# A change to a kernel

A Trainium2 kernel in Tile. Each change is traced through the code before it is run; then its result is given, and at the end why.

## The inputs

From the reference program:

~~~python
D_MODEL = 2048
BATCH = 1
SEQ = 256
DEPTH = 2
HEAD_DIM = 64
GROUP_WIDTH = D_MODEL // 4
MIX_WIDTH = 4 * GROUP_WIDTH
H_A = GROUP_WIDTH // HEAD_DIM
H_B = GROUP_WIDTH // HEAD_DIM
H_C = GROUP_WIDTH // HEAD_DIM
DIFF_HALF = HEAD_DIM
DIFF_VDIM = 2 * DIFF_HALF
H_D = GROUP_WIDTH // DIFF_VDIM
W_LORA = max(32, int(round(D_MODEL ** 0.5 * 1.8 / 32)) * 32)
A_LORA = max(32, int(round(D_MODEL ** 0.5 * 1.8 / 32)) * 32)
V_LORA = max(32, int(round(D_MODEL ** 0.5 * 1.3 / 32)) * 32)
G_LORA = max(32, int(round(D_MODEL ** 0.8 / 32)) * 32)
N_A_COLS = 3 * GROUP_WIDTH + W_LORA + A_LORA + G_LORA
N_IN = N_A_COLS + 9 * GROUP_WIDTH
A_SPLITS = [GROUP_WIDTH, 2 * GROUP_WIDTH, 3 * GROUP_WIDTH,
            3 * GROUP_WIDTH + W_LORA, 3 * GROUP_WIDTH + W_LORA + A_LORA]
D_FF = ((8 * D_MODEL + 3 * 256 - 1) // (3 * 256)) * 256
DILATIONS = ((128, 1), (512, 4), (2048, 16))
BLOCK = 128
NUM_BUCKETS = 32
MAX_DISTANCE = 2048
NORM_EPS = 1e-6
RWKV_LN_EPS = 64e-5
~~~

The reference program's inputs, by name, type and shape:

~~~text
x: float32 [1, 256, 2048]
c: float32 [1, 2048]
w_ada: float32 [2, 2048, 12288]
b_ada: float32 [2, 12288]
norm_gain: float32 [2, 2, 2048]
w_in: float32 [2, 2048, 6784]
w_out: float32 [2, 2048, 2048]
rel_bias: float32 [32, 12]
rwkv_mu: float32 [2, 2176]
rwkv_w0: float32 [2, 512]
rwkv_w_up: float32 [2, 96, 512]
rwkv_a0: float32 [2, 512]
rwkv_a_up: float32 [2, 96, 512]
rwkv_g_up: float32 [2, 448, 512]
rwkv_k_k: float32 [2, 512]
rwkv_k_a: float32 [2, 512]
rwkv_r_k: float32 [2, 8, 64]
rwkv_ln_w: float32 [2, 512]
rwkv_ln_b: float32 [2, 512]
vres_down: float32 [1, 2048, 64]
vres_mu: float32 [1, 64]
vres_up: float32 [1, 64, 512]
vres_bias: float32 [1, 512]
diff_lambda: float32 [2, 4, 64]
diff_subln: float32 [2, 128]
ffn_w13: float32 [2, 2048, 11264]
ffn_w2: float32 [2, 5632, 2048]
final_gain: float32 [2048]
~~~

## The kernel

This version passes the check below. Parts that the changes do not touch are left out, as marked.

~~~python
import itertools
import math
from collections import deque
from contextlib import ExitStack
import concourse.bass as bass
from concourse import mybir
F32 = mybir.dt.float32
F32R = mybir.dt.float32r
AF = mybir.ActivationFunctionType
ALU = mybir.AluOpType
PSUM = bass.MemoryType.PSUM
D, S, L = 2048, 256, 2
# ... lines 13 to 18 left out
DECAY = math.exp(-0.5)
# ... lines 20 to 22 left out
GROUPS = "BCD"
PLAIN = ((0, 1, 2), ())
_w = [[4 + 4 * "BCD".index(g) + i for i in range(4)] for g in GROUPS]
# ... lines 26 to 30 left out
def weight_plan():
    plan = []
    count = itertools.count()
    def put(src, l, groups, ks, nk=None, beside=False, whole=False):
        out = []
        for j, (name, cols) in enumerate(groups):
            n = sum(c for _, c in cols)
            k = nk or max(i for i in (2, 4, 8) if i * n <= 1024)
            i = next(count)
            out.append([dict(src=src, l=l, name=name, quad=i, k0=k0, nk=k, cols=cols, n=n, whole=j in whole if isinstance(whole, tuple) else whole)
                        for k0 in ks if k0 % k == 0])
        for g in zip(*out) if beside else out:
            plan.extend(g)
    for l in range(L):
# ... lines 45 to 66 left out
        for g in (outs[:2], outs[2:]):
            for i, part in enumerate(WO[:2]):
                put("w_out", l, g, part, whole=i in PLAIN[l])
        put("w_out", l, outs, WO[2], whole=2 in PLAIN[l])
        f0 = 0
        for c in CHUNKS:
            fs = [(f"f{p}", [(p * 128, 256), (DFF + p * 128, 256)]) for p in range(f0, f0 + c, 2)]
            if f0 == 0:
                put("w13", l, fs[:4], allk, beside=True)
                fs = fs[4:]
            put("w13", l, fs, allk)
            put("w2", l, [(f"p{q}", [(q * 512, 512)]) for q in range(4)], range(f0, f0 + c))
            f0 += c
    units, off, i = [], 0, 0
    while i < len(plan):
        m = i
        w = 0
        while m < len(plan) and plan[m]["whole"] == plan[i]["whole"] and w + plan[m]["nk"] * plan[m]["n"] <= (1024 if plan[i]["whole"] else UNIT):
            plan[m].update(unit=len(units), at=w)
            w += plan[m]["nk"] * plan[m]["n"]
            m += 1
        units.append((off, w, i, m))
# ... lines 89 to 91 left out
def vec_plan():
    names, n = {}, 0
    for name, w in (("b_ada", 96 * L), ("gain", 32 * L), ("final", 16), ("mu", 18 * L), ("w0", 4 * L), ("a0", 4 * L),
                    ("k_k", 4 * L), ("k_a", 4 * L), ("r_k", 4 * L), ("ln_w", 4 * L), ("ln_b", 4 * L),
                    ("vb", 4 * L), ("subln", L)):
        names[name] = n
        n += w
    return names, n
# ... lines 100 to 106 stand in the diff
NCONST = _n
def const_table():
    import numpy as np
    c = np.zeros((128, NCONST), np.float32)
    def put(name, a):
        o, w = CONST[name]
        c[:a.shape[0], o:o + a.shape[1]] = a
# ... lines 114 to 123 stand in the diff
    hs = np.zeros((128, 4, 8), np.float32)
    for j in range(4):
        for e in range(2):
            hs[64 * e:64 * e + 64, j, 2 * j + e] = 1.0
    put("hsel", hs.reshape(128, 32))
    hb = np.zeros((8, 4, 128), np.float32)
    for j in range(4):
        for e in range(2):
            hb[2 * j + e, j, 64 * e:64 * e + 64] = 1.0
    put("hbc", hb.reshape(8, 512))
    d = 255 - np.arange(384)
    dd = np.maximum(d, 0)
    large = 16 + (np.log(np.maximum(dd, 1).astype(np.float32) / np.float32(16)) / np.float32(math.log(128))
                  * np.float32(16)).astype(np.int32)
    b = np.where(dd < 16, dd, np.minimum(large, 31))
    put("onehot", (np.arange(32)[:, None] == b[None, :]).astype(np.float32))
# ... lines 140 to 142 left out
    mc = np.where(cnt > 0, np.log(np.maximum(cnt, 1)), NEG)
    md = np.where(d >= 0, 0.0, NEG)
    put("bmask", np.stack([mc] * 8 + [md] * 4).astype(np.float32))
# ... lines 146 to 155 left out
TABLES = {AF.Silu: 0, AF.Sqrt: 1, AF.Tanh: 2, AF.Exp: 2, AF.Sigmoid: 3}
# ... lines 157 to 171 left out
class Kern:
    def __init__(self, tc, nc, I, out, ctx, cfg):
        self.tc, self.I, self.out, self.cfg = tc, I, out, cfg
# ... lines 175 to 183 left out
        en = ctx.enter_context
        self.fix = en(tc.tile_pool(name="fix", bufs=1))
        self.heap = en(tc.tile_pool(name="heap", bufs=1))
        self.ps = en(tc.tile_pool(name="ps", bufs=1, space=PSUM))
        self.dr = en(tc.tile_pool(name="dr", bufs=1, space=bass.MemoryType.DRAM))
        self.uid = 0
        self.plan, self.units, _ = weight_plan()
# ... lines 191 to 195 left out
        self.width = cfg.get("width", 3)
        self.pfree = 4
        self.waiting = []
# ... lines 199 to 204 left out
    def name(self, s):
        self.uid += 1
        return f"{s}{self.uid}"
    def spend(self, e, op, a):
        out = a[0]
        n = free_size(out)
        if op == "dma_start":
# ... lines 212 to 216 left out
            if self.cur is not None:
# ... lines 218 to 234 left out
        elif e == "scalar":
            c = 100 + 0.833 * n
            table = TABLES.get(a[2])
            if table is not None and table != self.table:
# ... lines 239 to 243 left out
        s = max(self.clock[e], now)
        if self.cur is not None and e != "tensor":
            s = max(s, self.cur.made + self.cfg.get("lat", 120))
        self.clock[e] = s + c
        if self.cur is not None:
            self.cur.ready = max(self.cur.ready, s + c + self.margin)
            self.cur.made = s + c
# ... lines 251 to 259 stand in the diff
        return self.ps.tile([128, 512], F32, tag="m", name=self.name(n), bufs=4)
    def bank(self, n=1):
        me = self.cur
        self.waiting.append(me)
        while self.pfree < n or any(w.prio < me.prio for w in self.waiting):
            yield
        self.waiting.remove(me)
        self.pfree -= n
        t = [self.P() for _ in range(n)]
        return t[0] if n == 1 else t
    def drop(self, n=1):
        self.pfree += n
    def Q(self):
        t = self.ps.tile([128, 2, 512], F32, tag="q", name=self.name("q"), bufs=2)
# ... lines 274 to 276 left out
    def small(self, w, n="s"):
        return self.heap.tile([128, 16], F32, tag="sm", name=self.name(n), bufs=24)[:, :w]
    def C(self, name):
        o, w = CONST[name]
        return self.consts[:, o:o + w]
# ... lines 282 to 284 left out
    def load_unit(self):
        off, n, i, _ = self.units[self.next_dma]
        if self.plan[i]["whole"]:
            t = self.fix.tile([128, 1024], F32, tag=("hi", "lo")[i % 2], name=self.name("whole"), bufs=NCV)
        else:
            t = self.fix.tile([128, UNIT], F32, tag="raw", name=self.name("raw"), bufs=NRAW)
        w = self.I["wst"]
        src = bass.AP(tensor=w.tensor, offset=w.offset + off, ap=[[n, 128], [1, n]])
# ... lines 293 to 331 left out
            raw = self.heap.tile([128, 1024], F32, tag="ada", name=self.name("ar"), bufs=self.cfg.get("nada", 3))[:]
# ... lines 333 to 353 left out
        if which in (1, 4):
# ... lines 355 to 365 left out
    def ada_next(self):
        if not self.ada_in:
            self.ada_fetch()
        l, w, t, n, raw, _ = self.ada_in.popleft()
# ... lines 370 to 407 left out
        while self.jobs and sum(j.share for j in self.active if j.prio == 5) + self.jobs[0].share <= self.width:
# ... lines 409 to 416 left out
    def add(self, g, prio=5, share=1.0):
        j = Job(g, self.clock["tensor"], prio, share)
        if prio < 5:
            self.active.append(j)
            self.active.sort(key=lambda x: x.prio)
        else:
            self.jobs.append(j)
    def now(self, g):
        self.add(g, 0)
    def par(self, gens, width):
        me, act, q = self.cur, [], deque(gens)
# ... lines 428 to 443 left out
    def quad(self, name, hs, mode, first=None, acc=None, last=True, tail=0,
# ... lines 445 to 463 left out
        for h in range(h0, hN - tail):
# ... lines 465 to 468 left out
            for kk in range(u["nk"]):
# ... lines 470 to 473 left out
                st = h == h0 and kk == 0 and not acc
                en = h == hN - 1 and kk == u["nk"] - 1 and last
                np = 3 if lo is not None else 1
                for p in range(np):
                    w, x = ((hi, xh), (hi, xl), (lo, xh))[p] if np == 3 else (hi, hs[kt][2])
                    if mode == "ch":
                        for c, cw in enumerate(widths):
                            nc.tensor.matmul(q[c // 2][:cw, (c % 2) * 256:(c % 2) * 256 + 256],
                                             w[:, kk * n + c * 128:kk * n + c * 128 + cw], x[:, :],
                                             start=st and p == 0 and c % 2 == 0, stop=en and p == np - 1,
                                             skip_group_check=True)
# ... lines 485 to 494 left out
        if tail:
# ... lines 496 to 504 left out
            for c0 in range(0, 4, g):
                for i, (hi, lo, rdy) in enumerate(got):
                    self.clock["tensor"] = max(self.clock["tensor"], rdy)
                    u = self.plan[hN - tail + i]
                    for kk in range(u["nk"]):
                        x = hs[u["k0"] + kk]
                        parts = ((hi, x[0]), (hi, x[1]), (lo, x[0])) if lo is not None else ((hi, x[2]),)
                        for p, (w, y) in enumerate(parts):
                            for c in range(c0, c0 + g):
                                nc.tensor.matmul(q[c // 2][:, (c % 2) * 256:(c % 2) * 256 + 256],
# ... lines 515 to 517 left out
                                                 skip_group_check=True)
# ... lines 519 to 534 left out
        kt, w, i, raw = self.fly.popleft()
# ... lines 536 to 625 left out
    def beside(self, names, hs, step, done, mode="ch"):
# ... lines 627 to 650 left out
    def square(self, kt):
        sq = self.T(n="sq")
# ... lines 653 to 660 left out
    def make_h(self, l, s, rstd, whole=False):
        nc = self.nc
        hs = {}
        sc, sh = l * 96 + (16 if s == 0 else 64), l * 96 + (0 if s == 0 else 48)
        pend = []
        def begin(kt):
# ... lines 667 to 674 left out
            pend.append((kt, u, hi))
        def end():
            kt, u, hi = pend.pop(0)
            lo = self.T(F32R, "hl")
            if whole:
                nc.vector.tensor_tensor(lo[:], u[:], hi[:].bitcast(F32), ALU.subtract)
                hs[kt] = (hi, lo, u)
                return
            nc.vector.scalar_tensor_tensor(lo[:], u[:], self.mod[:, sh + kt:sh + kt + 1], hi[:].bitcast(F32), ALU.add,
                                           ALU.subtract)
            hs[kt] = (hi, lo)
        state = [0]
        def produce(upto, more=2):
            upto = min(KT - 1, upto)
            while len(hs) <= upto:
                while state[0] < KT and state[0] <= len(hs) + more:
# ... lines 691 to 693 left out
        return hs, produce, begin, end
    def shift_evac(self, ps, mucol, rows=128):
        nc = self.nc
        t = self.T(n="sh")
        om = self.omu[:rows, mucol:mucol + 1]
        mu = self.vecs[:rows, VEC["mu"] + mucol:VEC["mu"] + mucol + 1]
        nc.scalar.activation(t[:rows], ps[:rows, 0:256], AF.Identity, scale=om)
        nc.vector.scalar_tensor_tensor(t[:rows, 1:256], ps[:rows, 0:255], mu, t[:rows, 1:256], ALU.mult, ALU.add)
        return t
    def split(self, src, dsts):
        self.nc.scalar.activation(dsts[0], src, AF.Copy)
        self.nc.vector.tensor_tensor(dsts[1], src, dsts[0].bitcast(F32), ALU.subtract)
    def rw_head_pair(self, l, j, A, R):
        nc = self.nc
# ... lines 708 to 714 stand in the diff
        p, p2 = yield from self.bank(2)
        nc.tensor.matmul(p[:, 0:256], up[0][0:96, js], lo[0][0:96, :], start=True, stop=True)
# ... lines 717 to 785 stand in the diff
            for s, m in enumerate((bh, kh, v[j])):
                nc.tensor.transpose(pt[:, s * 128:s * 128 + 128], m[:, hf * 128:hf * 128 + 128], C("ident"))
# ... lines 788 to 794 stand in the diff
        v = A["v"]
        uv = self.T2(n="upv")
        nc.gpsimd.dma_start(uv[0:64, :], self.I["vup"][l - 1])
        yield
        for j in range(4):
            p = yield from self.bank()
            nc.tensor.matmul(p[:, 0:256], uv[0:64, j * 128:j * 128 + 128], A["lo"][5][0:64, :], start=True, stop=True)
# ... lines 802 to 808 stand in the diff
            tt(d[:], d[:], v[j][:], ALU.subtract)
            tt(g[:], g[:], d[:], ALU.mult)
            tt(v[j][:], v[j][:], g[:], ALU.add)
            R["v_ok"][j] = True
            yield
    def rwkv(self, l, A):
        nc = self.nc
        C = self.C
        tt, stt = nc.vector.tensor_tensor, nc.vector.scalar_tensor_tensor
        lo, k, v = A["lo"], A["k"], A["v"]
        def v4(name, j):
            return self.V(name, l * 4 + j)
        up = []
        for i in range(5):
            t = self.T2(n="up")
            (nc.gpsimd if l else nc.sync).dma_start(t[:], self.I["ups"][l, i])
            up.append(t)
        hbc = self.T2(n="hbc")
        (nc.gpsimd if l else nc.sync).dma_start(hbc[0:8, :], self.I["consts"][0:8, CONST["hbc"][0]:CONST["hbc"][0] + 512])
        while len(lo) < 5 + (l > 0):
            yield
        nc.scalar.activation(lo[0][0:96, :], lo[0][0:96, :], AF.Tanh)
        for i in range(5):
            p0 = 96 if i < 2 else 0
            nc.scalar.activation(lo[i][p0:128, :], lo[i][p0:128, :], AF.Sigmoid)
        while len(k) < 4:
            yield
        sqs = []
        for j in range(4):
            sq = self.T(n="ksq")
            nc.scalar.activation(sq[:], k[j][:], AF.Square, scale=v4("k_k", j))
            sqs.append(sq)
        yield
        pss = yield from self.bank()
        for j in range(4):
            nc.tensor.matmul(pss[0:8, 0:256], C("hsel")[:, j * 8:j * 8 + 8], sqs[j][:], start=j == 0, stop=j == 3)
        n8 = self.T(n="n8")
        nc.vector.tensor_scalar(n8[0:8, :], pss[0:8, 0:256], 1e-24, None, ALU.max)
        self.drop()
        nc.scalar.activation(n8[0:8, :], n8[0:8, :], AF.Sqrt)
        nc.vector.reciprocal(n8[0:8, :], n8[0:8, :])
        yield
# ... lines 851 to 875 stand in the diff
            m, nn = 31 - j, j // 2 + 1
            AT = at[j // 16][:].rearrange("p (j t) -> p j t", t=32)[:, j % 16:j % 16 + 1, j + 1:32]
            t3 = tmps[:, j % 2 * 256:j % 2 * 256 + nn * m].rearrange("p (n t) -> p n t", t=m)
            tt(t3, AT.to_broadcast([128, nn, m]), X3[:, 0:nn, j:j + 1].to_broadcast([128, nn, m]), ALU.mult)
            tt(X3[:, 0:nn, j + 1:32], X3[:, 0:nn, j + 1:32], t3, ALU.add)
            if j % self.cfg.get("iy", 5) == self.cfg.get("iy", 5) - 1:
                self.cur.ready = self.cur.made - self.cfg.get("ir", 0)
                yield
# ... lines 884 to 971 stand in the diff
        nc = self.nc
        lo, up = A["lo"], R["up"]
        for j in range(4):
            js = slice(j * 128, j * 128 + 128)
            p = yield from self.bank()
            for i in range(5):
                p0 = 96 if i < 2 else 0
                nc.tensor.matmul(p[:, 0:256], up[i][p0:128, js], lo[i][p0:128, :], start=i == 0, stop=i == 4)
# ... lines 980 to 995 stand in the diff
        yield
        pt = yield from self.bank()
        for j in range(4):
            nc.tensor.transpose(pt[:, j * 128:j * 128 + 128], yc[:, j * 128:j * 128 + 128], self.C("ident"))
        if hf == 0:
            R["yo"] = [self.T(n="yo") for _ in range(4)]
        for j in range(4):
# ... lines 1003 to 1016 stand in the diff
                self.ys[j] = R["yo"][j]
    def scores(self, G, j, pss):
        q, k = G["q"][j], G["k"][j]
        for a0, a1, n in ((0, 128, 128), (128, 256, 256)):
            for e in range(2):
                es = slice(64 * e, 64 * e + 64)
                self.nc.tensor.matmul(pss[e][:, a0:a0 + n], q[es, a0:a1], k[es, 0:n], start=True, stop=True)
    def transposed(self, att3):
        pt = yield from self.bank()
        for b in range(3):
            self.nc.tensor.transpose(pt[:, b * 128:b * 128 + 128], att3[:, b, :], self.C("ident"))
        return pt
    def A3(self, n):
        return self.T2(n=n)[:, 0:384]
    def attend(self, G, j, att, base):
        nc = self.nc
        aTs = []
        for e in range(2):
            pt = yield from self.transposed(att[e])
            aT = self.A3("aT")
            nc.scalar.activation(aT[:], pt[:, 0:384], AF.Copy)
            self.drop()
            aTs.append(aT)
            yield
        o = yield from self.bank()
        for b, (a0, a1, o0) in enumerate(((0, 256, 0), (256, 384, 128))):
            for e, aT in enumerate(aTs):
                es = slice(64 * e, 64 * e + 64)
                vs = slice((2 * j + e) * 64, (2 * j + e) * 64 + 64)
                nc.tensor.matmul(o[es, o0:256], G["v"][b][:, vs], aT[:, a0:a1], start=b == 0, stop=b == 1)
        y = self.T(n="y")
        nc.scalar.activation(y[:], o[:, 0:256], AF.Copy)
        self.drop()
        self.ys[base + j] = y
    def stick(self, G, j):
        nc = self.nc
        C = self.C
# ... lines 1054 to 1076 left out
            nc.vector.tensor_tensor_scan(om[:, ::-1], om[:, ::-1], C("sent")[:, ::-1], 1.0, ALU.mult, ALU.add)
# ... lines 1078 to 1086 left out
    def softmax_parts(self, pss, bts):
        nc = self.nc
        es, ms, ss = [], [], []
        for ps, bt in zip(pss, bts):
# ... lines 1091 to 1125 left out
    def diff(self, l, G, h):
        nc = self.nc
        bt = self.load_bias(8 + h)
# ... lines 1129 to 1148 left out
        sq, ss = self.T(n="osq"), self.small(2, "oss")
# ... lines 1150 to 1152 left out
        nc.scalar.activation(ss, ss, AF.Sqrt, bias=self.eps[:, 2:3], scale=1.0 / 128)
        yield
        nc.vector.reciprocal(ss, ss)
        on = self.T(n="on")
# ... lines 1157 to 1163 left out
            nc.tensor.transpose(po[:, b * 128:b * 128 + 128], on[:, b * 128:b * 128 + 128], self.C("ident"))
# ... lines 1165 to 1168 left out
    def setup(self):
        nc, fix, I = self.nc, self.fix, self.I
# ... lines 1171 to 1192 left out
        for _ in range(2):
# ... lines 1194 to 1196 left out
        for i in range(4):
# ... lines 1198 to 1205 left out
            for kt in range(4 * i, 4 * i + 4):
                sq = self.square(kt)
# ... lines 1208 to 1211 left out
        st = self.P("st")
# ... lines 1213 to 1217 left out
        for _ in range(4):
# ... lines 1219 to 1221 left out
        nc, fix, I = self.nc, self.fix, self.I
        nc.sync.dma_start(self.consts[:], I["consts"][:, 0:CONST["onehot"][0]])
        self.omu = fix.tile([128, 18 * L], F32, name="omu")
        nc.vector.tensor_scalar(self.omu[:], self.V("mu", 0, 18 * L), -1.0, 1.0, ALU.mult, ALU.add)
        self.oka = fix.tile([128, 4 * L], F32, name="oka")
        nc.vector.tensor_scalar(self.oka[:], self.V("k_a", 0, 4 * L), -1.0, 1.0, ALU.mult, ALU.add)
    def setup2(self):
        nc, fix, I = self.nc, self.fix, self.I
        self.subl = fix.tile([128, L], F32, name="subl")
        self.lam = fix.tile([128, L], F32, name="lam")
        for l in range(L):
# ... lines 1233 to 1237 left out
            pr, s2 = self.T(n="lp"), self.small(2)
            p3 = pr[:, 0:128].rearrange("p (a n) -> p a n", a=2)
# ... lines 1240 to 1257 left out
        scr = self.dr.tile([12, 384], F32, name="bscr")
# ... lines 1259 to 1264 left out
    def layer(self, l, rstd):
        nc = self.nc
        cfg = self.cfg
        self.ys = {}
        self.width = self.cfg.get("width", 3)
        hs, prod, hbegin, hend = self.make_h(l, 0, rstd, l == 0)
# ... lines 1271 to 1279 left out
        A = dict(lo=[], k=[], r=[], v=[])
# ... lines 1281 to 1298 left out
        else:
# ... lines 1300 to 1304 left out
            q = self.quad("k", hs, "ch")
            self.now(ev(q, "k", 6))
            q = self.quad("r", hs, "ch")
            self.now(ev(q, "r", 10))
            q = self.quad("v", hs, "ch")
            self.now(ev(q, "v", 14))
        for g in GROUPS:
            G = dict(q=[], k=[], v=[], aT={})
            def evq(q, key, sc, G, sp=None):
                for c in range(4):
                    t = self.T(n="qk")
                    s = slice((c % 2) * 256, (c % 2) * 256 + 256)
                    if sp:
                        nc.vector.scalar_tensor_tensor(t[:], q[c // 2][:, s], sc, sp[c // 2][:, s], ALU.mult, ALU.add)
                    else:
                        nc.scalar.activation(t[:], q[c // 2][:, s], AF.Copy, scale=sc)
                    G[key].append(t)
                    if c % 2:
                        yield
            def evv(q, G, g, sp=None):
                for hf in range(2):
                    t = self.T2(n="v")
                    if sp:
                        nc.vector.tensor_tensor(t[:], q[hf], sp[hf][:], ALU.add)
                    else:
                        nc.scalar.activation(t[:], q[hf], AF.Copy)
                    G["v"].append(t)
                    yield
                if g == "B":
                    for j in range(4):
                        self.add(self.stick(G, j), share=2.0)
                elif g == "C":
                    for j in range(4):
                        self.add(self.dilated(l, G, j), share=1.5)
                else:
                    self.width = self.cfg.get("dw", 3)
                    for h in range(4):
                        self.add(self.diff(l, G, h))
            q = self.quad("q" + g, hs, "ch")
            self.now(evq(q, "q", 0.125, G, spill.pop("q" + g, None)))
            q = self.quad("k" + g, hs, "ch")
            self.now(evq(q, "k", 1.0, G, spill.pop("k" + g, None)))
            q = self.quad("v" + g, hs, "tok")
            self.now(evv(q, G, g, spill.pop("v" + g, None)))
        self.x = []
        self.load_x(self.xd[:] if l else self.I["xt"], range(KT))
        def resid(q, c0, gcol, i, last=None, cs=range(4)):
            for c in cs:
                ot = c0 + c
                nc.vector.scalar_tensor_tensor(self.x[ot][:], q[c // 2][:, (c % 2) * 256:(c % 2) * 256 + 256],
                                               self.mod[:, gcol + ot:gcol + ot + 1], self.x[ot][:], ALU.mult,
                                               ALU.add)
                if last is not None:
                    sq = self.square(ot)
                    self.pend.append((ot, sq))
                if i and c % 2:
                    yield
        def ending(gcol):
            def done(q, cs):
                self.flush_stat()
                for _ in resid(q, 12, gcol, 0, True, cs):
# ... lines 1366 to 1369 left out
        def get(kt):
            at = order.index(kt)
            self.need(lambda: kt in self.ys)
            for k in order[at:at + 1 + self.cfg.get("ahead", 3)]:
                if k not in yp and k in self.ys:
                    y = self.ys[k]
                    if any(k in WO[i] for i in PLAIN[l]):
                        yp[k] = (None, None, y)
                        continue
                    yp[k] = (self.T(F32R, "yh"), self.T(F32R, "yl"))
                    self.split(y[:], (yp[k][0][:], yp[k][1][:]))
                    self.ys[k] = None
# ... lines 1382 to 1412 left out
        hs, prod, _, _ = self.make_h(l, 1, rstd)
# ... lines 1414 to 1421 left out
        for ci, c in enumerate(CHUNKS):
            act, seen = {}, set()
            def evf(q, p, banks=0):
                sg, a = self.T2(n="sg"), self.T2(n="ac")
                sg3, a3 = (t[:].rearrange("p (h n) -> p h n", h=2) for t in (sg, a))
# ... lines 1427 to 1491 left out
    def flush_stat(self):
        while self.pend:
            ot, sq = self.pend.pop(0)
# ... lines 1495 to 1517 left out
    def finish_stat(self):
        self.flush_stat()
        st = self.stat[1]
# ... lines 1521 to 1543 left out
def prepare(inp):
# ... lines 1545 to 1565 left out
    def put(name, i, a):
        a = np.asarray(a).reshape(-1)
        if a.size % 128:
            vecs[:a.size, VEC[name] + i] = a
        else:
            a = a.reshape(-1, 128).T
            vecs[:, VEC[name] + i:VEC[name] + i + a.shape[1]] = a
    for l in range(L):
        put("b_ada", 96 * l, g["b_ada"][l])
        put("gain", 32 * l, g["norm_gain"][l])
        mu = g["rwkv_mu"][l]
# ... lines 1577 to 1600 left out
def build(nc, d, cfg=None, oname="out_0_dram"):
    import concourse.tile as tile
    I = {n: nc.dram_tensor(n, a.shape, mybir.dt.from_np(a.dtype), kind="ExternalInput").ap() for n, a in d.items()}
# ... lines 1604 to 1619 left out
~~~

## The check

Each version is built for the chip and then run in the instruction-level simulator with its race detector on. The run must end, and the outputs must be finite and agree with the reference within bounds. A version can fail by a data race, a semaphore race, a deadlock, NaN or inf, wrong values, a read of memory that it has not written, or a refusal by the build. The simulator fills memory that was never written with NaN and refuses most reads of bytes that still belong to an earlier tile. Tile gives a tile its slot at its first write; tiles of one tag take their slots in the order in which the code first writes them, while other ready work may be reordered; a deadlock over slots is found when the kernel is built.

## Change 1, to the kernel above

~~~diff
--- before.py
+++ after.py
@@ -100,7 +100,7 @@
 VEC, NVEC = vec_plan()
 CONST = {}
 _n = 0
-for _name, _w in (("ident", 128), ("blk", 128), ("msk", 128), ("seg", 264), ("sent", 387),
+for _name, _w in (("ident", 128), ("blk", 128), ("msk", 256), ("seg", 264), ("sent", 387),
                   ("hsel", 32), ("onehot", 384), ("bmask", 384), ("hbc", 512)):
     CONST[_name] = (_n, _w)
     _n += _w
@@ -114,10 +114,11 @@
     put("ident", np.eye(128, dtype=np.float32))
     p = np.arange(128)
     put("blk", (p[:, None] // 64 == p[None, :] // 64).astype(np.float32))
-    jj, t = p[:, None] % 32, np.arange(32)[None, :]
+    jj, t = p[:, None] % 64, np.arange(64)[None, :]
     strict, incl = (jj < t).astype(np.float32), (jj <= t).astype(np.float32)
-    put("msk", np.concatenate([-strict, incl, strict, incl], 1))
-    put("seg", np.broadcast_to((np.arange(264) % 33 != 0).astype(np.float32), (128, 264)))
+    low = p[:, None] < 64
+    put("msk", np.concatenate([-strict, incl, np.where(low, incl, strict), np.where(low, strict, incl)], 1))
+    put("seg", np.broadcast_to((np.arange(264) % 65 != 0).astype(np.float32), (128, 264)))
     s = np.zeros((128, 387), np.float32)
     s[:, 128] = s[:, 386] = 1.0
     put("sent", s)
@@ -251,9 +252,9 @@
         k = (self.label, e)
         self.cat[k] = self.cat.get(k, 0.0) + c
     def T(self, dt=F32, n="t"):
-        return self.heap.tile([128, 256], dt, tag="k1", name=self.name(n), bufs=self.cfg.get("k1", 62))
+        return self.heap.tile([128, 256], dt, tag="k1", name=self.name(n), bufs=self.cfg.get("k1", 63))
     def T2(self, dt=F32, n="d"):
-        return self.heap.tile([128, 512], dt, tag="k2", name=self.name(n), bufs=self.cfg.get("k2", 19))
+        return self.heap.tile([128, 512], dt, tag="k2", name=self.name(n), bufs=self.cfg.get("k2", 20))
     def X(self, n="x"):
         return self.heap.tile([128, 264], F32, tag="kx", name=self.name(n), bufs=3)
     def P(self, n="m"):
@@ -708,7 +709,7 @@
         C = self.C
         tt, stt = nc.vector.tensor_tensor, nc.vector.scalar_tensor_tensor
         lo, r, k, v, up, n8 = A["lo"], A["r"], A["k"], A["v"], R["up"], R["n8"]
-        c3 = lambda ap: ap.rearrange("p (c t) -> p c t", t=32)
+        c3 = lambda ap: ap.rearrange("p (c t) -> p c t", t=64)
         def v4(name):
             return self.V(name, l * 4 + j)
         js = slice(j * 128, j * 128 + 128)
@@ -717,69 +718,80 @@
         nc.tensor.matmul(p[:, 256:512], up[1][0:96, js], lo[1][0:96, :], start=True, stop=True)
         nc.tensor.matmul(p2[:, 0:256], R["hbc"][0:8, js], n8[0:8, :], start=True, stop=True)
         sg, cs = self.X("sg"), self.X("cs")
-        sg3, cs3 = (t[:].rearrange("p (c t) -> p c t", t=33) for t in (sg, cs))
+        sg3, cs3 = (t[:, 0:260].rearrange("p (c t) -> p c t", t=65) for t in (sg, cs))
         nc.gpsimd.memset(sg3[:, :, 0:1], 0.0)
-        nc.scalar.activation(sg3[:, :, 1:33], c3(p[:, 0:256]), AF.Sigmoid, bias=v4("w0"))
+        nc.scalar.activation(sg3[:, :, 1:65], c3(p[:, 0:256]), AF.Sigmoid, bias=v4("w0"))
         a = self.T(n="a")
         nc.scalar.activation(a[:], p[:, 256:512], AF.Sigmoid, bias=v4("a0"))
         kn = self.T(n="kn")
         stt(kn[:], k[j][:], v4("k_k"), p2[:, 0:256], ALU.mult, ALU.mult)
         self.drop(2)
         yield
-        nc.vector.tensor_tensor_scan(cs[:], C("seg"), sg[:], 0.0, ALU.mult, ALU.add)
+        nc.vector.tensor_tensor_scan(cs[:, 0:260], C("seg")[:, 0:260], sg[:, 0:260], 0.0, ALU.mult, ALU.add)
         f, t = self.T(n="f"), k[j]
         nc.vector.tensor_scalar(f[:], a[:], v4("k_a"), self.oka[:, l * 4 + j:l * 4 + j + 1], ALU.mult, ALU.add)
         tt(t[:], t[:], f[:], ALU.mult)
         tt(a[:], kn[:], a[:], ALU.mult)
         yield
         e2, e3 = self.X("e2"), self.T(n="e3")
-        e23 = e2[:].rearrange("p (c t) -> p c t", t=33)
-        nc.scalar.activation(e2[:], cs[:], AF.Exp, scale=-DECAY)
-        nc.scalar.activation(c3(e3[:]), cs3[:, :, 1:33], AF.Exp, scale=DECAY)
+        e23 = e2[:, 0:260].rearrange("p (c t) -> p c t", t=65)
+        nc.scalar.activation(e2[:, 0:260], cs[:, 0:260], AF.Exp, scale=-DECAY)
+        nc.scalar.activation(c3(e3[:]), cs3[:, :, 1:65], AF.Exp, scale=DECAY)
         while len(r) <= j:
             yield
         kqj = self.T2(n="kq")
-        kq4 = kqj[:].rearrange("p (c s t) -> p c s t", s=2, t=32)
-        tt(kq4[:, :, 1, :], c3(r[j][:]), e23[:, :, 1:33], ALU.mult)
+        kq3 = kqj[:]
+        kq_r, kq_a = (bass.AP(tensor=kq3.tensor, offset=kq3.offset + o, ap=[list(kq3.ap[0]), [256, 2], [st, 2], [1, 64]])
+                      for o, st in ((0, 192), (64, 64)))
+        c4 = lambda ap: ap.rearrange("p (h g) t -> p h g t", g=2)
+        tt(kq_r, c4(c3(r[j][:])), c4(e23[:, :, 1:65]), ALU.mult)
         rk = r[j]
         stt(rk[:], rk[:], v4("r_k"), t[:], ALU.mult, ALU.mult)
         yield
         p3 = yield from self.bank()
         nc.tensor.matmul(p3[:, 0:256], C("blk"), rk[:], start=True, stop=True)
-        tt(kq4[:, :, 0, :], c3(kn[:]), e23[:, :, 0:32], ALU.mult)
+        tt(kq_a, c4(c3(kn[:])), c4(e23[:, :, 0:64]), ALU.mult)
         dall = R["dall"]
-        nc.vector.tensor_copy(dall[:, j, :], e23[:, :, 32])
+        nc.vector.tensor_copy(dall[:, j, :], e23[:, :, 64])
         bt, kt = a, t
         tt(bt[:], a[:], e3[:], ALU.mult)
         tt(kt[:], t[:], e3[:], ALU.mult)
-        R["kq"][j] = kq4
+        R["kq"][j] = kqj
         while len(v) <= j or not R["v_ok"][j]:
             yield
+        if l == 0:
+            nc.gpsimd.dma_start(self.vfirst[j], v[j][:])
         bn = self.T(n="bn")
         tt(bn[:], p3[:, 0:256], v[j][:], ALU.mult)
         self.drop()
-        R["bonus"][j] = bn
-        yield
-        dbc = dall[:, j, :, None].to_broadcast([128, 8, 32])
+        nc.gpsimd.dma_start(R["gb"][j, :, 0, :], bn[:])
+        R["bonus"][j] = True
+        yield
+        dbc = dall[:, j, :, None].to_broadcast([128, 4, 64])
         bh, kh = self.T(n="bh"), self.T(n="kh")
         tt(c3(bh[:]), c3(bt[:]), dbc, ALU.mult)
         tt(c3(kh[:]), c3(kt[:]), dbc, ALU.mult)
         ab = yield from self.bank(2)
-        absb = self.T2(n="ab")
-        ab3 = absb[:].rearrange("p (q n) -> p q n", q=4)
-        for e in range(2):
-            es = slice(64 * e, 64 * e + 64)
-            for c in range(8):
-                g, hf = c % 4, c // 4
-                for s, m in enumerate((bt, kt)):
-                    o = hf * 128 + s * 64
-                    nc.tensor.matmul(ab[e][32 * g:32 * g + 32, o:o + 64], m[es, c * 32:c * 32 + 32],
-                                     kq4[es, c, :, :], start=True, stop=True)
-        for e in range(2):
-            tt(ab3[:, 2 * e:2 * e + 2, :], ab[e][:, 0:256].rearrange("p (q n) -> p q n", q=2),
-               C("msk")[:, None, :].to_broadcast([128, 2, 128]), ALU.mult)
+        ba, br, kar = self.T(n="ba"), self.T(n="br"), self.T2(n="kar")
+        ba4, br4, kar4 = (t[:].rearrange("p (e h n) -> p e h n", e=2, h=2) for t in (ba, br, kar))
+        for s, m in enumerate((bt, kt)):
+            for hf in range(2):
+                for g in range(2):
+                    c = 2 * hf + g
+                    ks = [(0, 0, 128)] if s or g else [(0, 64, 64), (64, 0, 64)]
+                    for o, i, n in ks:
+                        for e in range(2):
+                            es = slice(64 * e, 64 * e + 64)
+                            o1 = hf * 256 + s * 128 + o
+                            nc.tensor.matmul(ab[e][64 * g:64 * g + 64, o1:o1 + n], m[es, c * 64:c * 64 + 64],
+                                             kqj[es, c * 128 + i:c * 128 + i + n], start=True, stop=True)
+        for t4, o, n in ((ba4, 0, 64), (br4, 64, 64), (kar4, 128, 128)):
+            for e in range(2):
+                tt(t4[:, e, :, :], ab[e].rearrange("p (h n) -> p h n", h=2)[:, :, o:o + n],
+                   C("msk")[:, None, o:o + n].to_broadcast([128, 2, n]), ALU.mult)
         self.drop(2)
-        nc.gpsimd.dma_start(R["scr"][4 * j:4 * j + 4].rearrange("q p t -> p q t"), ab3[:, :, 0:32])
+        nc.gpsimd.dma_start(R["scr"][4 * j:4 * j + 4].rearrange("q p t -> p q t"),
+                            ba[:].rearrange("p (q n) -> p q n", q=4))
         yield
         for hf in range(2):
             pt = yield from self.bank()
@@ -788,7 +800,7 @@
             nc.scalar.activation(R["TM"][hf][:, :, js], pt[:, 0:384].rearrange("p (s n) -> p s n", s=3), AF.Copy)
             self.drop()
             yield
-        R["AB"][j] = absb[:].rearrange("p (e h n) -> p e h n", e=2, h=2)
+        R["AB"][j] = (br4, kar4)
     def rw_vres(self, l, A, R):
         nc = self.nc
         tt = nc.vector.tensor_tensor
@@ -802,7 +814,8 @@
             g = self.T(n="vg")
             nc.scalar.activation(g[:], p[:, 0:256], AF.Sigmoid, bias=self.V("vb", l * 4 + j))
             self.drop()
-            d = self.vfirst[j]
+            d = self.T(n="vf")
+            nc.gpsimd.dma_start(d[:], self.vfirst[j])
             while len(v) <= j:
                 yield
             yield
@@ -851,25 +864,29 @@
         self.ada_narrow()
         TM = [self.heap.tile([128, 1536], F32, tag="tm", name=self.name("tm"), bufs=2)
               .rearrange("p (s n) -> p s n", s=3) for _ in range(2)]
-        dall = self.heap.tile([128, 4, 8], F32, tag="dall", name=self.name("dall"), bufs=1)
-        scr = self.dr.tile([16, 128, 32], F32, tag="scr", name=self.name("scr"), bufs=2)
+        dall = self.heap.tile([128, 4, 4], F32, tag="dall", name=self.name("dall"), bufs=1)
+        scr = self.dr.tile([16, 128, 64], F32, tag="scr", name=self.name("scr"), bufs=2)
         scr2 = self.dr.tile([2, 64, 512], F32, tag="scr2", name=self.name("scr2"), bufs=2)
         kq, AB, bonus = {}, {}, {}
-        R = dict(up=up, n8=n8, hbc=hbc, TM=TM, dall=dall, scr=scr, kq=kq, AB=AB, bonus=bonus, v_ok=[l == 0] * 4)
+        R = dict(up=up, n8=n8, hbc=hbc, TM=TM, dall=dall, scr=scr, kq=kq, AB=AB, bonus=bonus, gb=self.dr.tile([4, 128, 2, 256], F32, tag="gb", name=self.name("gb"), bufs=2), v_ok=[l == 0] * 4)
         if l == 0:
-            self.vfirst = v
+            self.vfirst = self.dr.tile([4, 128, 256], F32, name="vfirst")
         self.add(self.rw_gate(A, R), 3)
         gens = [self.rw_head_pair(l, j, A, R) for j in range(4)]
         yield from self.par(([self.rw_vres(l, A, R)] if l else []) + gens, 2 + (l > 0))
         at = [self.T2(n="at") for _ in range(2)]
         xt = self.T2(n="xt")
         X3 = xt[:].rearrange("p (n t) -> p n t", t=32)
-        sc3 = scr[:].rearrange("q (g j) t -> (q g) (j t)", g=4)
         nc.gpsimd.memset(xt[:], 0.0)
         for e in range(2):
             nc.gpsimd.memset(xt[64 * e:64 * e + 64, e:512:34], 1.0)
+        sc_ = scr[:]
+        for e in range(2):
             for i in range(2):
-                nc.gpsimd.dma_start(at[i][64 * e:64 * e + 64, :], sc3[:, 512 * i:512 * i + 512])
+                for b in range(2):
+                    nc.gpsimd.dma_start(at[i][64 * e + b:64 * e + 64:2, :],
+                                        bass.AP(tensor=sc_.tensor, offset=sc_.offset + b * 2080 + i * 1024,
+                                                ap=[[4096, 32], [64, 16], [1, 32]]))
         tmps = self.T2(n="iv")
         yield
         for j in range(31):
@@ -884,88 +901,120 @@
         for e in range(2):
             nc.gpsimd.dma_start(scr2[e], xt[64 * e:64 * e + 64, :])
         yield
-        TTt = self.T2(n="TT")
-        TT3 = TTt[:].rearrange("p (q t) -> p q t", t=32)
+        NT = self.T2(n="NT")
+        for a in range(2):
+            nc.gpsimd.dma_start(NT[64 - 64 * a:128 - 64 * a, :].rearrange("p (q t) -> p q t", t=32),
+                                scr[:, 64 * a:64 * a + 64, 32:64].rearrange("q p t -> p q t"))
+        TQ = [self.T2(n="TT") for _ in range(2)]
+        for t in TQ:
+            nc.gpsimd.memset(t[:], 0.0)
+        XT, XN, VS = self.T2(n="XT"), self.T2(n="XN"), self.T2(n="VS")
+        X3, N3, XN3, V3 = (t[:].rearrange("p (q t) -> p q t", t=32) for t in (XT, NT, XN, VS))
         s2 = scr2[:]
         for e in range(2):
-            nc.gpsimd.dma_start(TT3[e:128:2], bass.AP(tensor=s2.tensor, offset=s2.offset + e * 64 * 512,
-                                                      ap=[[32, 64], [2048, 16], [1, 32]]))
-        yield
+            for a in range(2):
+                nc.gpsimd.dma_start(X3[64 - 64 * a + e:128 - 64 * a:2],
+                                    bass.AP(tensor=s2.tensor, offset=s2.offset + e * 64 * 512 + a * 1024,
+                                            ap=[[32, 32], [2048, 16], [1, 32]]))
+        yield
+        T4 = [t[:].rearrange("p (q t) -> p q t", t=64) for t in TQ]
+        nc.vector.transpose(XN[:], XT[:])
+        for i in range(2):
+            for g in range(4):
+                P = slice(32 * g, 32 * g + 32)
+                o = g % 2 * 32
+                nc.scalar.activation(T4[i][P, :, o:o + 32], X3[P, 8 * i:8 * i + 8, :], AF.Copy)
+        yield
+        vp = yield from self.bank()
+        for q in range(16):
+            for a in range(2):
+                P, N = slice(64 * a, 64 * a + 32), slice(64 * a + 32, 64 * a + 64)
+                nc.tensor.matmul(vp[N, q * 32:q * 32 + 32], N3[P, q, :], XN3[P, q, :], start=True, stop=True)
+        for a in range(2):
+            N = slice(64 * a + 32, 64 * a + 64)
+            nc.scalar.activation(VS[N, :], vp[N, :], AF.Copy)
+        self.drop()
+        yield
+        vp = yield from self.bank()
+        for q in range(16):
+            for a in range(2):
+                P, N = slice(64 * a, 64 * a + 32), slice(64 * a + 32, 64 * a + 64)
+                nc.tensor.matmul(vp[P, q * 32:q * 32 + 32], V3[N, q, :], X3[N, q, :], start=True, stop=True)
+        v3 = vp[:].rearrange("p (q t) -> p q t", t=32)
+        for a in range(2):
+            P = slice(64 * a, 64 * a + 32)
+            for i in range(2):
+                nc.scalar.activation(T4[i][P, :, 32:64], v3[P, 8 * i:8 * i + 8, :], AF.Copy)
+        self.drop()
+        yield
+        Ss = [self.T2(n="S") for _ in range(2)]
+        for t in Ss:
+            nc.gpsimd.memset(t[:], 0.0)
         Sx = None
-        for c in range(8):
-            g, hf = c % 4, c // 4
-            P = slice(32 * g, 32 * g + 32)
+        for c in range(4):
+            g, hf = c % 2, c // 2
+            P, H = slice(64 * g, 64 * g + 64), slice(64 - 64 * g, 128 - 64 * g)
             if g == 0:
-                XY = yield from self.bank(2)
                 sa0, sa = self.T2(n="sa0"), self.T2(n="sa")
-            def state_part(col, which, Sx):
+                yc, mu = self.T2(n="yc"), self.small(8)
+            vc = TM[hf][P, 2, :]
+            XY = yield from self.bank()
+            for h in range(8):
+                j, e = divmod(h, 2)
+                nc.tensor.matmul(XY[:, h * 64:h * 64 + 64], AB[j][1][P, e, hf, :], vc[:, h * 64:h * 64 + 64],
+                                 start=h == 0, stop=c == 0, skip_group_check=True)
+            if c:
                 for j in range(4):
-                    for e in range(2):
-                        es = slice(64 * e, 64 * e + 64)
-                        nc.tensor.matmul(XY[e][P, col + j * 64:col + j * 64 + 64], kq[j][es, c, which, :],
-                                         Sx[es, j * 64:j * 64 + 64], start=j == 0, stop=False, skip_group_check=True)
-            def chunk_part(col, w, rhs, st, en):
+                    nc.tensor.matmul(XY[:, j * 128:j * 128 + 128], kq[j][:, c * 128:c * 128 + 128],
+                                     Sx[:, j * 128:j * 128 + 128], start=False, stop=True, skip_group_check=True)
+            nc.scalar.activation(sa0[H, :], XY[H, :], AF.Copy, scale=-1.0)
+            Sd = None
+            if c in (1, 2):
+                Sd = self.T(n="Sd")
                 for e in range(2):
-                    for j in range(4):
-                        h = 2 * j + e
-                        nc.tensor.matmul(XY[e][P, col + j * 64:col + j * 64 + 64], AB[j][P, e, hf, w:w + 32],
-                                         rhs[:, h * 64:h * 64 + 64], start=st and j == 0, stop=en,
-                                         skip_group_check=True)
-            if c:
-                state_part(0, 0, Sx)
-            chunk_part(0, 64, TM[hf][P, 2, :], c == 0, True)
-            s3 = sa0[P, :].rearrange("p (j e v) -> p j e v", j=4, e=2)
-            for e in range(2):
-                o3 = XY[e][P, 0:256].rearrange("p (j v) -> p j v", j=4)
-                if e and self.cfg.get("sd", 0):
-                    nc.vector.tensor_scalar(s3[:, :, e, :], o3, -1.0, None, ALU.mult)
-                else:
-                    nc.scalar.activation(s3[:, :, e, :], o3, AF.Copy, scale=-1.0)
-            Sd = None
-            if Sx is not None and c < 7:
-                Sd = self.T(n="Sd")
-                tt(Sd[:].rearrange("p (j v) -> p j v", j=4), Sx[:].rearrange("p (j v) -> p j v", j=4),
-                   dall[:, :, c:c + 1].to_broadcast([128, 4, 64]), ALU.mult)
+                    es = slice(64 * e, 64 * e + 64)
+                    tt(Sd[es, :].rearrange("p (j v) -> p j v", j=4),
+                       Sx[es, :].rearrange("p (j v) -> p j v", j=4)[:, :, 64 * e:64 * e + 64],
+                       dall[es, :, c:c + 1].to_broadcast([64, 4, 64]), ALU.mult)
             yield
             p1 = yield from self.bank()
             for h in range(8):
-                nc.tensor.matmul(p1[P, h * 64:h * 64 + 64], TT3[P, 2 * h + hf, :], sa0[P, h * 64:h * 64 + 64],
-                                 start=True, stop=True)
+                nc.tensor.matmul(p1[P, h * 64:h * 64 + 64], T4[h // 4][H, 2 * (h % 4) + hf, :],
+                                 sa0[H, h * 64:h * 64 + 64], start=True, stop=True)
             nc.scalar.activation(sa[P, :], p1[P, :], AF.Copy)
             self.drop()
             yield
-            Sprev = Sx
-            if c < 7:
+            if c < 3:
                 p2 = yield from self.bank()
-                for s, m in ((1, TM[hf][P, 2, :]), (0, sa[P, :])):
+                for s, m in ((1, vc), (0, sa[P, :])):
                     for h in range(8):
                         j, e = divmod(h, 2)
                         es = slice(64 * e, 64 * e + 64)
                         nc.tensor.matmul(p2[es, j * 64:j * 64 + 64], TM[hf][P, s, h * 64:h * 64 + 64],
                                          m[:, h * 64:h * 64 + 64], start=s == 1 and j == 0, stop=s == 0,
                                          skip_group_check=True)
-                Sx = self.T(n="S")
-                if Sd is None:
-                    nc.vector.tensor_copy(Sx[:], p2[:, 0:256])
-                else:
-                    tt(Sx[:], p2[:, 0:256], Sd[:], ALU.add)
+                Sx = Ss[c % 2]
+                for e in range(2):
+                    es = slice(64 * e, 64 * e + 64)
+                    d3 = Sx[es, :].rearrange("p (j v) -> p j v", j=4)[:, :, 64 * e:64 * e + 64]
+                    p3 = p2[es, 0:256].rearrange("p (j v) -> p j v", j=4)
+                    if Sd is None:
+                        nc.vector.tensor_copy(d3, p3)
+                    else:
+                        tt(d3, p3, Sd[es, :].rearrange("p (j v) -> p j v", j=4), ALU.add)
                 self.drop()
-            if c:
-                state_part(256, 1, Sprev)
-            chunk_part(256, 96, TM[hf][P, 2, :], c == 0, False)
-            chunk_part(256, 32, sa[P, :], False, True)
-            if g == 3:
-                mu, var = self.small(8), self.small(8)
-                yc, sq = self.T2(n="yc"), self.T2(n="ysq")
-                yc3 = yc[:].rearrange("p (h v) -> p h v", h=8)
-                for e in range(2):
-                    y3 = XY[e][:, 256:512].rearrange("p (j v) -> p j v", j=4)
-                    me = mu[:, e:8:2]
-                    nc.vector.tensor_reduce(me, y3, mybir.AxisListType.X, ALU.add)
-                    nc.vector.tensor_scalar(me, me, -1.0 / 64, None, ALU.mult)
-                    tt(yc3[:, e:8:2, :], y3, me[:, :, None].to_broadcast([128, 4, 64]), ALU.add)
-                self.drop(2)
-                self.add(self.group_norm(l, hf, yc, sq, var, R), 1)
+            for h in range(8):
+                j, e = divmod(h, 2)
+                nc.tensor.matmul(XY[P, h * 64:h * 64 + 64], AB[j][0][P, e, hf, :], sa[P, h * 64:h * 64 + 64],
+                                 start=False, stop=True, skip_group_check=True)
+            yield
+            y3 = XY[P, :].rearrange("p (h v) -> p h v", h=8)
+            nc.vector.tensor_reduce(mu[P, :], y3, mybir.AxisListType.X, ALU.add)
+            nc.vector.tensor_scalar(mu[P, :], mu[P, :], -1.0 / 64, None, ALU.mult)
+            tt(yc[P, :].rearrange("p (h v) -> p h v", h=8), y3, mu[P, :, None].to_broadcast([64, 8, 64]), ALU.add)
+            self.drop()
+            if g == 1:
+                self.add(self.group_norm(l, hf, yc, self.T2(n="ysq"), self.small(8), R), 1)
             yield
         self.ada_wide = True
     def rw_gate(self, A, R):
@@ -980,16 +1029,25 @@
             g = self.T(n="gate")
             nc.scalar.activation(g[:], p[:, 0:256], AF.Copy)
             self.drop()
-            R["gate", j] = g
+            nc.gpsimd.dma_start(R["gb"][j, :, 1, :], g[:])
+            R["gate", j] = True
             yield
     def group_norm(self, l, hf, yc, sq, var, R):
         nc = self.nc
         yc3 = yc[:].rearrange("p (h v) -> p h v", h=8)
         nc.scalar.activation(sq[:], yc[:], AF.Square)
+        hs = slice(hf * 128, hf * 128 + 128)
+        while any(("gate", j) not in R for j in range(4)):
+            yield
         yield
         nc.vector.tensor_reduce(var, sq[:].rearrange("p (h v) -> p h v", h=8), mybir.AxisListType.X, ALU.add)
         yield
         nc.scalar.activation(var, var, AF.Sqrt, bias=self.eps[:, 1:2], scale=1.0 / 64)
+        gb = []
+        for j in range(4):
+            t = self.T(n="gb")[:].rearrange("p (w n) -> p w n", w=2)
+            nc.gpsimd.dma_start(t, R["gb"][j, :, :, hs])
+            gb.append(t)
         yield
         nc.vector.reciprocal(var, var)
         nc.vector.tensor_tensor(yc3, yc3, var[:, :, None].to_broadcast([128, 8, 64]), ALU.mult)
@@ -1003,14 +1061,11 @@
             nc.scalar.activation(R["yo"][j][:, hf * 128:hf * 128 + 128], pt[:, j * 128:j * 128 + 128], AF.Identity,
                                  scale=self.V("ln_w", l * 4 + j), bias=self.V("ln_b", l * 4 + j))
         self.drop()
-        while any(("gate", j) not in R for j in range(4)):
-            yield
-        yield
-        hs = slice(hf * 128, hf * 128 + 128)
+        yield
         for j in range(4):
             yo = R["yo"][j]
-            nc.vector.tensor_tensor(yo[:, hs], yo[:, hs], R["bonus"][j][:, hs], ALU.add)
-            nc.vector.tensor_tensor(yo[:, hs], yo[:, hs], R["gate", j][:, hs], ALU.mult)
+            nc.vector.tensor_tensor(yo[:, hs], yo[:, hs], gb[j][:, 0, :], ALU.add)
+            nc.vector.tensor_tensor(yo[:, hs], yo[:, hs], gb[j][:, 1, :], ALU.mult)
         yield
         if hf:
             for j in range(4):
~~~

### Trace

1. Inventory, in diff order.
   - Constants: `msk` 128 to 256 columns, masks modulo 64, `seg` period 65.
   - Pools: `k1` 62 to 63, `k2` 19 to 20.
   - `rw_head_pair`: chunk length 64, new `kqj` layout, `ba`/`br`/`kar` in place of `absb`, DMAs to `self.vfirst[j]`, `R["gb"]` and the wider `scr`.
   - `rw_vres`: reloads the first value from DRAM.
   - `rwkv`: `dall` [128,4,4], `at` loads, 64-wide inverse assembled in `TQ`, block-diagonal states `Ss`, four chunks, one `XY` bank.
   - `rw_gate` and `group_norm`: gate and bonus travel through DRAM.

2. Masks. Chunk parity g sits on partitions 64g of `ab[e]`, and `jj` is p mod 64. Columns 0:64 are -strict, 64:128 incl, 128:192 incl for low rows and strict for high rows, 192:256 the opposite. `hbc` and `onehot` shift by 128 columns, and the shown readers go through `CONST`. The `consts` allocation is left out.

3. Does the scan read unwritten columns? `sg3` covers 260 = 4*65 columns; the memset fills 0, 65, 130, 195 and the sigmoid the rest. The scan, both exponentials and `e23` stop at 260. Columns 260 to 263 are never read. `seg` is zero at 0, 65, 130, 195, so each chunk restarts.

4. Can 64 steps overflow? The cumulative sigmoid is at most 64, so `e3` is at most exp(38.8), near 7e16, and `e2` at least 1e-17. Both are ordinary fp32 numbers. Masked products stay finite, so multiplying by zero gives zero and not NaN.

5. `kqj` layout. `kq_r` starts at 0 with steps 256 and 192: chunks 0..3 land at 0, 192, 256, 448. `kq_a` starts at 64 with steps 256 and 64: 64, 128, 320, 384. All eight 64-wide runs are disjoint and fill 512. Even chunks hold [r,a], odd chunks [a,r]. The partition entry is copied from `kq3.ap[0]`, and since the runs stay within the 512 columns, no later dimension moves between partitions.

6. The `ab` products. For s=0, g=0 the two pieces swap a to output 0 and r to 64; for g=1 the natural order already gives a, r. For s=1 the order follows the chunk. With g=0 low rows see r under incl and a under strict; with g=1 high rows see a under strict and r under incl. That agrees with step 2. The last offset is 256+128+128 = 512, the bank end. Row tile e writes only bank `ab[e]`, so the two row tiles never share a bank. Every column of `ba`, `br` and `kar` is produced.

7. `scr` to `at`. One (q,g) block is 64*64 = 4096 elements; 32 of them. `b * 2080` is row 32, column 32, and `i * 1024` is 16 rows. Partition 64e+2m+b receives block 4q+2g+b, rows 16i to 16i+15. First trip: e=0, i=0, b=0 goes to partitions 0,2..62. Last: e=1, i=1, b=1 reads from 3104; its maximum is 3104+31*4096+15*64+31 = 131071, exactly the last element of 16*128*64. In bounds.
   Is the destination form acceptable? It is [32,512] while the source is [32,16,32]: equal counts, unequal ranks. The shown DMAs of the earlier version have equal shapes. The Trainium skill does not say that the builder asks for this; it remains a risk of a refusal.

8. Inversion and `scr2`. The j loop over 31 columns is unchanged on 32-blocks. In the reload, the partition step 32, count 32 runs over n=0..15 of block b=0, then on into b=1, because a block is 512. Source index pp gives row 2pp+e, and destination 64-64a+e+2pp agrees. The q step 2048 is four blocks and a*1024 two. Chunk parity 0 is thus on partitions 64..127, parity 1 on 0..63.

9. Assembly of the 64 inverse. `NT` holds columns 32:64 of the negated matrix on the same swapped halves; its upper 32 rows are N12. The diagonal copies use `o = g % 2 * 32`, correct for both halves. `nc.vector.transpose` transposes each 32x32 block, giving X11 transposed in `XN3[P, q, :]`. The first product is N12^T X11^T on N; used as the stationary operand it gives X11 N12 X22 on P, written to columns 32:64. With N negated, this is the inverse's upper block. The lower-left stays zero through the memset. `VS` and `vp` are read only on the quadrants written.

10. Does `vp` collide? a=0 is row tile 0 into quadrant 1; a=1 is row tile 64 into quadrant 3, same bank. The second pass is 32 to quadrant 0 and 96 to quadrant 2. The skill's page "PSUM — Partial Sum Buffer" reports a collision measured for two row tiles in one bank and one quadrant, while it quotes a vendor rule for the bank as a whole. Here the quadrants differ, so the measured condition is absent, but the broader rule is not met. This stays a moderate risk under B.

11. Chunk loop, c=0: g=0, P=0:64, H=64:128. `XY` with `start=h == 0` clears bits in all four quadrants; heads 1..7 overwrite their own columns. Output rows 0:64 are the r rows, 64:128 the a rows. `sa0[H]` takes the negated a rows; `T4[...][H]` is parity 0's inverse by step 8. `p1[P]` goes to `sa[P]`. The final `br` product adds on `XY[P]`, whose bits are set. c=1 swaps the halves, and `kq` order [a,r] swaps with it.

12. State. `Ss` are zeroed, and only diagonal places [es, j*128+64e] are written, so the K=128 product separates the heads. c=0 writes `Ss[0]` by copy, c=1 scales `Ss[0]` into `Sd` and writes `Ss[1]`, c=2 writes `Ss[0]`, c=3 only reads. `dall[:, j, :]` has the four chunk ends. Both operands of each vector operation start on the same partition.

13. Banks. `XY` is one bank, released every chunk; `p1` and `p2` each have a `drop`; both `vp` banks and both `ab` banks have theirs. At most two are held by this generator inside the loop, where the old one held three.

14. Norm. `mu[P]` and `yc[P]` are written for both parities before `group_norm` is added at g=1. Tokens 128hf+64g match partition 64g. `group_norm` waits for all four gate entries before loading `gb`; bonus DMAs precede the end of `par`. So every byte of `gb` has an earlier writer, and Tile orders the DRAM accesses. Rows [w,n] fit 256 columns.

15. `vfirst` is written in layer 0 for j=0..3 after `v[j]` exists, and the tile is created before the head generators. Layer 1 reads it into fresh `vf`, which is then changed in place.

16. Slots. Bonus, gate and first-value tiles leave `k1`, and four `br` enter. In `k2`, four `kq` and four `kar` live on; `NT`, `TQ`, `XT`, `XN`, `VS` add six to eight after `at` and `xt` retire, then `TQ`, `Ss`, `sa0`, `sa`, `yc`, `ysq` make 16. Concurrent attention tiles share the 20, so pressure on slots is real, but the printed lines show no cycle. Space grows by about 3.5 KiB; the total cannot be formed.

17. Weighing. The arithmetic closes in every traced place. What remains is possible only: a rank mismatch in the `at` DMA, row tiles in one `vp` bank, and `k2` pressure. The riskiest new access is the reload of `scr2` across block boundaries, closed by `ap=[[32, 32], [2048, 16], [1, 32]]`. The forecast is a pass.

Verdict before the run: it passes the check (chance of passing: 75 in 100).

### Result

The version deadlocked.

~~~text
DeadlockException: Deadlock detected!
Tile aT724_4044 (needed by I-4045, InstActivation from kernel.py::155) is waiting for a slot of tag 'k2' of pool 'heap' (bufs=20); all of that tag's slots are held by S699_3908, S700_3909, TT641_3603, TT642_3604, aT720_4016, e709_3946, e712_3952, kar389_2018, kar399_2068, kar486_2565, kar509_2699, kq351_1851, kq360_1879, kq448_2369, kq468_2490, sa0701_3912, sa702_3913, v557_2961, v560_2996, yc703_3914.
Tile ar732_4102 (needed by I-4103, InstDMACopy from kernel.py::155) is waiting for a slot of tag 'ada' of pool 'heap' (bufs=3); all of that tag's slots are held by ar722_4035, ar725_4052, ar729_4076.
If the tiles on a line above must be live at the same time, raise bufs= for their tag or give some of them another tag.
  line 1671, in kernel: build(nc, d)
  line 1660, in build: with tile.TileContext(nc) as tc, ExitStack() as ctx:
~~~

## Trying a fix

All 20 'k2' slots are held: fifteen by the recurrence (four kq, four kar, two TT, two S, sa0701, sa702, yc703), five by v557, v560, e709, e712, aT720. In `attend`, aT720 frees only after the `o` products, which need aT724. Later banks of tag 'm' queue behind `o`, so likely the chunk work that frees sa702 and the transposes that free e709 wait too. The 'ada' line (ar732 behind ar722, ar725, ar729) is likely a consequence. The change set this off with two TT, two S and yc allocated at the first chunk. Space for more slots is unproven, so tiles should be shared: sa0 and sa use opposite halves, one state suffices because its readers precede its update, and ysq can take the finished sa. VS fits XN's unused quadrants.

~~~diff
--- before.py
+++ after.py
@@ -909,5 +909,6 @@
         for t in TQ:
             nc.gpsimd.memset(t[:], 0.0)
-        XT, XN, VS = self.T2(n="XT"), self.T2(n="XN"), self.T2(n="VS")
+        XT, XN = self.T2(n="XT"), self.T2(n="XN")
+        VS = XN
         X3, N3, XN3, V3 = (t[:].rearrange("p (q t) -> p q t", t=32) for t in (XT, NT, XN, VS))
         s2 = scr2[:]
@@ -948,7 +949,6 @@
         self.drop()
         yield
-        Ss = [self.T2(n="S") for _ in range(2)]
-        for t in Ss:
-            nc.gpsimd.memset(t[:], 0.0)
+        St = self.T2(n="S")
+        nc.gpsimd.memset(St[:], 0.0)
         Sx = None
         for c in range(4):
@@ -956,5 +956,5 @@
             P, H = slice(64 * g, 64 * g + 64), slice(64 - 64 * g, 128 - 64 * g)
             if g == 0:
-                sa0, sa = self.T2(n="sa0"), self.T2(n="sa")
+                sa0 = sa = self.T2(n="sa")
                 yc, mu = self.T2(n="yc"), self.small(8)
             vc = TM[hf][P, 2, :]
@@ -994,5 +994,5 @@
                                          m[:, h * 64:h * 64 + 64], start=s == 1 and j == 0, stop=s == 0,
                                          skip_group_check=True)
-                Sx = Ss[c % 2]
+                Sx = St
                 for e in range(2):
                     es = slice(64 * e, 64 * e + 64)
@@ -1015,5 +1015,5 @@
             self.drop()
             if g == 1:
-                self.add(self.group_norm(l, hf, yc, self.T2(n="ysq"), self.small(8), R), 1)
+                self.add(self.group_norm(l, hf, yc, sa, self.small(8), R), 1)
             yield
         self.ada_wide = True
~~~

The recurrence now holds thirteen 'k2' tiles where it held fifteen, leaving seven for attention, which needed a sixth. No space is added. Each shared tile is overwritten only after its earlier readers in program order, and the halves never overlap within a step. The risk is a later peak, when the first half's `yc` and square overlap the next `sa` and `yc`, or in layer 1 or the `diff` jobs; a fault in values may also have been hidden by the deadlock. Chance of passing: 66 in 100.

The patched version deadlocked.

~~~text
DeadlockException: Deadlock detected!
Tile e801_4351 (needed by I-4354, InstCustomDveAnt from kernel.py::155) is waiting for a slot of tag 'k2' of pool 'heap' (bufs=20); all of that tag's slots are held by S698_3907, TT641_3603, TT642_3604, e782_4309, e785_4315, e790_4327, e793_4333, e798_4345, kar389_2018, kar399_2068, kar486_2565, kar509_2699, kq351_1851, kq360_1879, kq448_2369, kq468_2490, sa763_4231, v751_4153, v756_4178, yc700_3910.
Tile ar808_4409 (needed by I-4410, InstDMACopy from kernel.py::155) is waiting for a slot of tag 'ada' of pool 'heap' (bufs=3); all of that tag's slots are held by ar772_4264, ar779_4301, ar804_4362.
If the tiles on a line above must be live at the same time, raise bufs= for their tag or give some of them another tag.
  line 1671, in kernel: build(nc, d)
  line 1660, in build: with tile.TileContext(nc) as tc, ExitStack() as ctx:
~~~

### A second try, on top of the first

The first shortage is gone: the run reaches e801 instead of aT724, but the first patch fell short of the later peak. Of the 20 'k2' slots, the recurrence holds thirteen (S698, two TT, four kar, four kq, yc700, sa763). Attention holds v751, v756 and five e tiles: e782, e785, e790, e793, e798. With e801 they make three pairs, likely the three `diff` jobs that `dw` admits. The second half's yc, named beside sa763, is still to be written while yc700 lives, so the demand is 14 + 2 + 6 = 22. The 'ada' line (ar808) is again likely a consequence. This repair looks for two slots without new space. The state moves into two 'kx' slots, idle after the head pairs, and at most two `diff` jobs run together.

~~~diff
--- before.py
+++ after.py
@@ -949,6 +949,7 @@
         self.drop()
         yield
-        St = self.T2(n="S")
-        nc.gpsimd.memset(St[:], 0.0)
+        St = [self.X("S") for _ in range(2)]
+        for t in St:
+            nc.gpsimd.memset(t[:], 0.0)
         Sx = None
         for c in range(4):
@@ -967,5 +968,6 @@
                 for j in range(4):
                     nc.tensor.matmul(XY[:, j * 128:j * 128 + 128], kq[j][:, c * 128:c * 128 + 128],
-                                     Sx[:, j * 128:j * 128 + 128], start=False, stop=True, skip_group_check=True)
+                                     Sx[j // 2][:, j % 2 * 128:j % 2 * 128 + 128], start=False, stop=True,
+                                     skip_group_check=True)
             nc.scalar.activation(sa0[H, :], XY[H, :], AF.Copy, scale=-1.0)
             Sd = None
@@ -974,7 +976,8 @@
                 for e in range(2):
                     es = slice(64 * e, 64 * e + 64)
-                    tt(Sd[es, :].rearrange("p (j v) -> p j v", j=4),
-                       Sx[es, :].rearrange("p (j v) -> p j v", j=4)[:, :, 64 * e:64 * e + 64],
-                       dall[es, :, c:c + 1].to_broadcast([64, 4, 64]), ALU.mult)
+                    for i in range(2):
+                        tt(Sd[es, i * 128:i * 128 + 128].rearrange("p (j v) -> p j v", j=2),
+                           Sx[i][es, 0:256].rearrange("p (j v) -> p j v", j=2)[:, :, 64 * e:64 * e + 64],
+                           dall[es, 2 * i:2 * i + 2, c:c + 1].to_broadcast([64, 2, 64]), ALU.mult)
             yield
             p1 = yield from self.bank()
@@ -997,10 +1000,12 @@
                 for e in range(2):
                     es = slice(64 * e, 64 * e + 64)
-                    d3 = Sx[es, :].rearrange("p (j v) -> p j v", j=4)[:, :, 64 * e:64 * e + 64]
-                    p3 = p2[es, 0:256].rearrange("p (j v) -> p j v", j=4)
-                    if Sd is None:
-                        nc.vector.tensor_copy(d3, p3)
-                    else:
-                        tt(d3, p3, Sd[es, :].rearrange("p (j v) -> p j v", j=4), ALU.add)
+                    for i in range(2):
+                        ic = slice(i * 128, i * 128 + 128)
+                        d3 = Sx[i][es, 0:256].rearrange("p (j v) -> p j v", j=2)[:, :, 64 * e:64 * e + 64]
+                        p3 = p2[es, ic].rearrange("p (j v) -> p j v", j=2)
+                        if Sd is None:
+                            nc.vector.tensor_copy(d3, p3)
+                        else:
+                            tt(d3, p3, Sd[es, ic].rearrange("p (j v) -> p j v", j=2), ALU.add)
                 self.drop()
             for h in range(8):
@@ -1393,5 +1398,5 @@
                         self.add(self.dilated(l, G, j), share=1.5)
                 else:
-                    self.width = self.cfg.get("dw", 3)
+                    self.width = min(2, self.cfg.get("dw", 3))
                     for h in range(4):
                         self.add(self.diff(l, G, h))
~~~

The counted demand falls from 22 to 19 of 20: thirteen for the recurrence at the overlap of two yc tiles, two v, four e. No space is added, since 'kx' keeps three slots and the state takes two. A width of 2 still admits jobs of share 1.5 and 2.0. The risks are layer 1's different interleaving, a group change with four v tiles alive, and the values of the new chunked form, which no run has tested yet. Chance of passing: 60 in 100.

The patched version passed the check.

The passing check confirms that the shortage is gone and the values hold; the version was not run on a chip. The cure lowers real demand but gives up a third concurrent `diff` job. The move of the state and the narrower width were not tested apart, so the run does not show that both are needed.

In the first try, of `TT`, `S` and `yc` only `yc` is made at the first chunk; `TT` and `S` are made before the loop. "22" adds an unseen overlap: the message shows 21. The `aT` pairing is inferred from the names, and the pairing of the `e` tiles and the idle 'kx' rest partly on left-out lines. Whether `k2` could grow instead is open, since the space left is not printed.

## Why change 1 failed

The deciding rule comes from the messages: a tile waits until a slot of its tag is free. Before the change the recurrence held 11 slots midway through the first half: four `kq`, four `ab`, one `TT`, `sa0`, `sa`. Its states used `k1`, and `yc` was written only at `g == 3`. With six attention tiles that is 17 of 19. The change adds four tiles there for one slot. A full tag alone only makes a tile wait; it is a deadlock when no holder can reach its last use before the waiting tile is written. The message reports that state, and the path over the banks given in the first try remains an inference.

On a chip. The build stops while the instructions are being ordered, so no program exists and nothing reaches a chip.

The trace in hindsight. Step 16 went wrong. It counted the recurrence correctly, "make 16", then closed with "the printed lines show no cycle" without adding the attention tiles that run beside it or comparing with the old count. The old peak with `ysq` is 13 against 19 slots, the new one 16 against 20, so the room left for everything else fell from six to four. Printed `evv` keeps two `v` tiles per group, and `attend` needs two `aT` at once: those four already fill that room, before any further tile of a running job. Step 17 then listed this pressure last and wrongly forecast a pass.

The first try stopped at the shortage shown: it left seven slots, while the two `v` and six `e` of the second message need eight.

The patched version keeps the `at` DMA of step 7 and the `vp` matmuls of step 10. Its pass shows that the build accepts the unequal ranks. For step 10 it shows only that the simulator raised no collision, so the question of the broader bank rule on a chip stays open.

To carry over. When a change moves states into a shared tag or makes more tiles of it live in a long loop, compare old and new peaks with the slot count, then add the tiles that concurrent jobs must hold together, such as both `aT` of `attend`, at every job mix that runs beside the loop and not just at the one that a message shows.
